# A change to a kernel

A Trainium2 kernel in raw Bass. Each change is traced through the code before it is run; then its result is given, and at the end why.

## The inputs

From the reference program:

~~~python
D_MODEL = 1024
BATCH = 1
SEQ = 256
DEPTH = 2
GRID_W = 64
CTX_LEN = 256
D_MIX = 1024
HEAD_DIM = 64
EPS = 1e-6
A_GROUPS = 4
A_WIDTH = A_GROUPS * HEAD_DIM
CHUNK = 128
B_HEADS = 8
B_KV_HEADS = 2
B_GROUP = B_HEADS // B_KV_HEADS
B_WIDTH = B_HEADS * HEAD_DIM
B_KV_WIDTH = B_KV_HEADS * HEAD_DIM
Q_BLOCK = 128
ATTN_SCALE = HEAD_DIM ** -0.5
ROPE_THETA = 10000.0
HALF_ROT = HEAD_DIM // 2
ROPE_FREQS = HALF_ROT // 2
C_HEADS = 4
C_WIDTH = C_HEADS * HEAD_DIM
M_CHUNK = 128
F_BIAS_LO = 3.0
F_BIAS_HI = 6.0
SPLIT_SIZES = (A_WIDTH, A_WIDTH, A_WIDTH,
               B_WIDTH, B_KV_WIDTH, B_KV_WIDTH, B_WIDTH,
               C_WIDTH, C_WIDTH, C_WIDTH, C_WIDTH, C_WIDTH, 4 * C_HEADS)
D_IN = 3 * A_WIDTH + 2 * B_WIDTH + 2 * B_KV_WIDTH + 5 * C_WIDTH + 4 * C_HEADS
N_MIXERS = 2
N_A_LAYERS = (DEPTH + 1) // 2
N_B_LAYERS = DEPTH // 2
ATTN_SCALE_2 = HEAD_DIM ** -0.5
A_DILATED = ((128, 1), (512, 4), (2048, 16))
A_N_GROUPS = 3
B_HEADS_2 = D_MODEL // HEAD_DIM
def setup_inputs(seed=0):
    out = dict(first_inputs(seed))
    for name, value in second_inputs(seed + 1).items():
        if name != "x":
            out[name + "_2"] = value
    return out
def setup_inputs(seed=0):
    import zlib
    import numpy as np
    out = dict(_drawn_inputs(seed))
    spreads = {}
    factors = {'b_ada': 4.506,
     'g_norm': 5.502,
     'b_s': 8.0,
     'g_q': 8.0,
     'g_k': 8.0,
     'g_head': 8.0,
     'norm_mix_2': 8.0,
     'norm_ffn_2': 4.813,
     'rel_bias_2': 4.696,
     'a_q_norm_2': 8.0,
     'a_k_norm_2': 8.0,
     'b_f_bias_2': 8.0,
     'b_q_norm_2': 8.0,
     'b_k_norm_2': 8.0,
     'router_group_b_2': 7.751,
     'router_expert_b_2': 8.0}
    for name, (base, spread) in spreads.items():
        noise = np.random.default_rng([zlib.crc32(name.encode()), seed]).standard_normal(out[name].shape)
        drawn = base * np.exp(spread * noise) if base else spread * noise
        out[name] = __import__('jax').numpy.asarray(drawn.astype(out[name].dtype))
    for name, factor in factors.items():
        out[name] = (out[name] * factor).astype(out[name].dtype)
    return out
~~~

## The kernel

This version passes the check below. Parts that the changes do not touch are left out, as marked.

~~~python
from contextlib import ExitStack
import numpy as np
import concourse.bass as bass
from concourse import mybir
F32 = mybir.dt.float32
F32R = mybir.dt.float32r
ALU = mybir.AluOpType
ACT = mybir.ActivationFunctionType
AX = mybir.AxisListType
D = 1024
KB = D // 128
T = 4
LAT = (2, 3)
HD = 64
EPS = 1e-6
NEG = -1e30
ROWS_EARLY, ROWS_LATE = 6, 21
EARLY_BEFORE, LATE_BEFORE = 10, 20
X_BLOCK1, X_MOE = 6, (10, 14)
D_IN = 3344
AU, AV, AZ, BQ, BK, BV, BZ, CQ, CK, CV, CO, CZ, CG = 0, 256, 512, 768, 1280, 1408, 1536, 2048, 2304, 2560, 2816, 3072, 3328
RING = 6
SLOT = 2048
GELU = 0.7978845608028654
N_EXP = 16
CONV = 3
FF = 256
PLACES = ((0,), (0, 1), (1,), (1,))
SMALLEST, FIRST_SMALL = 3, 3
EXPERTS = [(s, e) for e in range(4) for s in (1, 0, 2, 3)]
MOE_UNITS = [(x, t) for x, (s, _) in enumerate(EXPERTS) for t in PLACES[s]]
MOE_ITEMS = [(0, 0), (0, 1)] + [it for x in range(1, N_EXP) for it in ((x, 0), (x, 1), (x - 1, 2))] + [(N_EXP - 1, 2)]
R_HOT, R_G16, R_LOGITS = 72, 192, 256
CHUNKS = [(3072, 3344), (1024, 1536), (512, 1024), (0, 512), (2048, 2560), (2560, 3072), (1536, 2048)]
CTX_LAST = [(3328, 3344), (1280, 1536), None, None, (2304, 2560), (2560, 2816), None]
CTX_PRODUCTS = [(3216, 3344)] + CTX_LAST[1:]
VC, VCC, VC2, VG, VNM, VNF, VBS = 0, 8, 16, 24, 40, 56, 72
NVA = 80
K_ID, K_J, K_U, K_L, K_MU, K_ML, K_ONE, K_COS, K_SIN, K_W4, K_EPS, K_D1, K_D2, K_D3, K_H, K_SIDES, K_SUM = \
    0, 128, 256, 384, 512, 640, 768, 896, 1024, 1152, 1156, 1157, 1165, 1168, 1192, 1208, 1210
NK = 1230
HANKEL = 384
DILATION = ((128, 1), (512, 4), (2048, 16))
MODS_BEHIND = ({0: (('ada', 0, 4),), 1: (('ada', 0, 5), ('ada', 1, 0)), 2: (('ada', 1, 1),), 3: (('ada', 1, 2), ('ada', 1, 3)), 4: (('ada', 1, 4), ('ada', 1, 5))},
               {1: (('ada2', 0, 4),), 2: (('ada2', 0, 5),)})
MODS_AHEAD_OF_OUTPUTS = 3
FIRST_MODS = (0, 2, 1, 3)
# ... lines 48 to 54 stand in the diff
SIDE_CHUNK = (6, 5)
EVICT_BY = ((0, 512, ACT.Gelu_apprx_tanh), (512, 768, ACT.Silu), (1536, 2048, ACT.Silu), (2816, 3072, ACT.Sigmoid), (3072, 3328, ACT.Silu))
def evict_parts(lo, hi):
    cuts = sorted({lo, hi} | {x for a, b, _ in EVICT_BY for x in (a, b) if lo < x < hi})
    return [(a, b, ([f for x, y, f in EVICT_BY if x <= a and b <= y] + [ACT.Copy])[0]) for a, b in zip(cuts, cuts[1:])]
def max_steps(group):
    t0, blocks, _ = group
    return [(t, a) for t in range(2) for a in range(2)] if blocks == 4 else [(None, a) for a in range(2)]
def ring_items():
    items = []
    def chunk(kind, layer, lo, hi):
        for half in range(2):
            items.append((kind, layer, lo, hi, half))
    for half in range(2):
        for c in FIRST_MODS[2 * half:2 * half + 2]:
            chunk("ada", 0, c * 512, c * 512 + 512)
        items.append(("win", 0, *CHUNKS[0], half))
    for n in range(len(CHUNKS)):
        if n + 1 < len(CHUNKS):
            items.append(("win", 0, *CHUNKS[n + 1], 0))
        for kind, layer, c in MODS_BEHIND[0].get(n, ()):
            chunk(kind, layer, c * 512, c * 512 + 512)
        if n + 1 < len(CHUNKS):
            items.append(("win", 0, *CHUNKS[n + 1], 1))
    for c in MODS_DURING[0]:
        chunk("ada2", 0, c * 512, c * 512 + 512)
    for n in range(2):
        chunk("wout", 0, n * 512, n * 512 + 512)
    chunk("ada2", 0, MODS_AHEAD_OF_OUTPUTS * 512, MODS_AHEAD_OF_OUTPUTS * 512 + 512)
    for n, (lo, hi) in enumerate(CHUNKS):
        chunk("win", 1, lo, hi)
        for kind, layer, c in MODS_BEHIND[1].get(n, ()):
            chunk(kind, layer, c * 512, c * 512 + 512)
    for c in MODS_DURING[1]:
        chunk("ada2", 0, c * 512, c * 512 + 512)
    for n in range(2):
        chunk("wout", 1, n * 512, n * 512 + 512)
    for half in range(2):
        for g in range(3):
            for part in range(3):
                lo = g * 3072 + part * 1024 + half * 512
                chunk("awin", 0, lo, lo + 512)
                if 3 * g + part in MODS_DILATED[half]:
                    layer, c = MODS_DILATED[half][3 * g + part]
                    chunk("ada2", layer, c * 512, c * 512 + 512)
        for c in MODS_BEHIND_DILATED[half]:
            chunk("ada2", 1, c * 512, c * 512 + 512)
    for half in range(2):
        for n in range(2):
            items.append(("awout", 0, n * 512, n * 512 + 512, half))
    items.append(("moe", 0))
    items.append(("bwf", 0))
    for c in range(6):
        chunk("bwin", 0, c * 512, c * 512 + 512)
        if c in MODS_FORGET:
            layer, ch = MODS_FORGET[c]
            chunk("ada2", layer, ch * 512, ch * 512 + 512)
    for half in range(2):
        for n in range(2):
            items.append(("bwout", 0, n * 512, n * 512 + 512, half))
    items.append(("moe", 1))
    return items
def build(nc, A, out):
    es = ExitStack()
    with es:
# ... lines 120 to 180 left out
        WB = [split(f"WB_{i}", 2048, at).rearrange("p (c s n) -> p c s n", c=2, s=2)
              for i, at in enumerate((gr_at, pt_at + 4 * 1024))]
# ... lines 183 to 190 left out
        ps = es.enter_context(nc.psum_tensor("ps", [128, 4096], F32))[:, :]
        hankel = nc.dram_tensor("hankel", [2, 3, 48, HANKEL], F32).ap()
        def bank(b, lo=0, hi=512):
            return ps[:, b * 512 + lo:b * 512 + hi]
# ... lines 195 to 221 left out
        def S(name):
            if name not in sem:
                sem[name] = es.enter_context(nc.semaphore(name))
            return sem[name]
# ... lines 226 to 229 left out
        for name in ("const_in", "rows_in", "rows_late", "x_in", "oh_in", "chain_dve", "chain_act", "pe_freed", "dve_freed",
                     "vec_T", "vec_cols", "silu_e", "silu_done", "ada_sums", "ada_cols", "mods_done",
# ... lines 232 to 246 left out
            def at(self, name):
                return self.n.get(name, 0)
# ... lines 249 to 252 left out
        for n, it in enumerate(flat):
# ... lines 254 to 259 left out
        for n, it in enumerate(flat):
            per_slot[n % RING] += 2 if it[0] == "moe" and it[3] < 2 else 1
            fills.append(per_slot[n % RING])
        def dma_item(sp, n):
# ... lines 264 to 268 left out
            else:
                kind, layer, lo, hi, half = it
                w = A[{"ada": "w_ada", "ada2": "w_ada_2", "win": "w_in", "wout": "w_out", "awin": "a_w_in_2",
# ... lines 272 to 277 left out
        for n, it in enumerate(flat):
            kind = it[0]
            if kind == "ada":
# ... lines 281 to 283 left out
            if kind == "ada2":
# ... lines 285 to 327 left out
        ADA_ORDER = [(0, ch) for ch in FIRST_MODS] + [it[1:] for n in range(7) for it in MODS_BEHIND[0].get(n, ())]
        def ada_index(l, ch):
            return ADA_ORDER.index((l, ch))
# ... lines 331 to 367 left out
        def _(sp):
# ... lines 369 to 381 left out
            def late_rows():
# ... lines 383 to 391 left out
                for a, name in enumerate(("a_q_norm_2", "a_k_norm_2", "b_q_norm_2", "b_k_norm_2")):
# ... lines 393 to 397 left out
            while n < len(flat):
# ... lines 399 to 417 left out
                if part < 2:
                    d4 = slot(n).rearrange("p (k w n) -> p k w n", k=4, w=2)
                    for w, name in enumerate(("w_gate_2", "w_up_2")):
# ... lines 421 to 464 left out
        def released_block(q):
            ch, k = q // 8, q % 8
            return ("b_used", 7 * ch + k + 1) if k < 7 else ("proj", mixer_units(ch))
        def mixer_units(ch):
            first = "awin" if ch < 18 else "bwin"
            at = [m for m, it in enumerate(flat) if it[0] == first][0]
            return units_at[at] + 2 * (ch if ch < 18 else ch - 18)
# ... lines 472 to 486 left out
        ident_r, causal, both = rounded[:, 0:128], [rounded[:, 128:256], rounded[:, 256:384]], rounded[:, 384:400]
# ... lines 488 to 498 left out
        def row_steps(l):
            return [(g, t, a) for g, group in enumerate(GROUPS[l]) for t, a in max_steps(group)]
# ... lines 501 to 507 left out
        def forget_chunks():
            return [(kind, 1024 * a + 512 * h, (FQT[:, 4 * h:4 * h + 4, :], FKT[:, 4 * h:4 * h + 4, :],
                                                 FV[:, :, h, 64:1088].rearrange("p t (h n) -> p t h n", h=8)[:, :, :, 0:64])[a])
                    for a, kind in enumerate("qkv") for h in range(2)]
# ... lines 512 to 541 left out
        def act_block2(act, c, link, norm, transposed_rows, evict, from_dve, rstd_small, exponentials, row_sums, row_logs, gate_rows_out, s_):
# ... lines 543 to 563 left out
            def qkv(item_kind, chunks, first, gain, beside=None):
# ... lines 565 to 582 left out
                for n, (kind, _, dst) in enumerate(chunks):
# ... lines 584 to 625 left out
            def forget_attention():
                for p in range(8):
                    row_sums(p, 8, NM2, RS2, [(i, lo, hi, 16 * i + 2 * p + t) for i in range(2)
                                              for t, (lo, hi) in enumerate(((0, 128), (128, 384)))])
                row_logs(RS2)
                gate_rows_out(1)
                for p in range(8):
                    x = exponentials(p, 384)
                    for i in range(2):
                        for b, cols in enumerate((slice(0, 256), slice(256, 384))):
# ... lines 636 to 651 left out
            def moe(i):
# ... lines 653 to 703 left out
                for x, (s, e) in enumerate(EXPERTS):
# ... lines 705 to 708 left out
                                      ).then_inc(S("moe_exp"), 1)
                    for u, n in us[:-1]:
                        gate(u, n)
                    u, n = us[-1]
                    if x + 1 < N_EXP:
                        high(MOE_ITEMS.index((x + 1, 1)), (0,))
                    if s == SMALLEST:
                        act.wait_ge(S("moe_gu"), n)
                        s_.activation(low_products(x), bank(u)[0:64, :], ACT.Copy).then_inc(S("moe_low"), 1)
                    else:
                        gate(u, n)
                    if x + 1 < N_EXP:
                        high(MOE_ITEMS.index((x + 1, 1)), (1,))
                    if s == SMALLEST:
                        act.wait_ge(S("moe_sum"), 4 * i + e + 1)
                        gate(u, n)
                    high(MOE_ITEMS.index((x, 2)))
                    for u, n in us:
                        act.wait_ge(S("moe_T"), n)
                        s_.activation(HP[:, 0, 256 * u:256 * u + 256], bank(u, 0, 256), ACT.Copy
                                      ).then_inc(S("moe_hT"), 1)
                    if x + 2 < N_EXP:
                        high(MOE_ITEMS.index((x + 2, 0)))
                    if x == FIRST_SMALL - 3:
                        act.wait_ge(S("x_lo"), 2 * i + 2)
                        link(s_.activation(XD[:, :, 0:64], XP[:, 1, :, 192:256].bitcast(F32), ACT.Copy))
                        s_.activation(XD[:, :, 64:128], XP[:, 0, :, 192:256].bitcast(F32), ACT.Copy).then_inc(S("x_small"), 1)
            transposed_rows(LAT, lambda s: A2[:, 0, 0, :], lambda s: M2[:, 0, 0:8], dst=XR)
            act.wait_ge(S("gains"), 1)
            entrance("awin", dilated_chunks(0), 0, 3)
            for half in range(2):
                qkv("awin", dilated_chunks(half), 9 * half, 0)
                dilated_attention(half)
            gate_rows_out(1)
            moe(0)
            norm(LAT, lambda s: A2[:, 1, 0, :], lambda s: M2[:, 1, 0:8], dst=XR)
            act.wait_ge(S("pv"), c.at("units"))
            entrance("bwin", forget_chunks(), 18, 5)
            for t in range(2):
                evict(FL[:, 16 * t:16 * t + 16], lambda b: b[:, 0:16])
            def log_sigmoid():
                act.wait_ge(S("lf_abs"), 1)
                link(s_.activation(BB[:, 0:32], BB[:, 0:32], ACT.Exp, scale=-1.0))
                s_.activation(BB[:, 0:32], BB[:, 0:32], ACT.Ln, bias=ones[:, 0:1]).then_inc(S("lf_ln"), 1)
            qkv("bwin", forget_chunks(), 18, 2, log_sigmoid)
            forget_attention()
            moe(1)
        def dve_block2(dve, c, invert_rstd, link, to, tt, ts, from_act, from_pe, ada_ops, feed_forward_scale, mods, norm, row_max, split_max, columns_of, out_proj, v):
            def split_x(n, half):
                dve.wait_ge(S("y_hi"), 2 * n + half - 1)
                ks = slice(4 * half, 4 * half + 4)
                tt(YP[:, 1, ks], XR[:, ks], YP[:, 0, ks].bitcast(F32), ALU.subtract).then_inc(S("y_lo"), 1)
            def low_of(item_kind, chunks, first, n, k):
                if n == len(chunks):
                    return
                q = 8 * (first + n) + k
                w, _ = block_weights(item_kind, 0, chunks, k, n)
                b = block_slot(q)
                dve.wait_ge(S("b_hi"), q + 1)
                tt(b[:, 1], w, b[:, 0].bitcast(F32), ALU.subtract).then_inc(S("b_lo"), 1)
            def entrance(item_kind, chunks, first, x):
                for half in range(2):
                    split_x(x, half)
                    for k in (2 * half, 2 * half + 1):
                        low_of(item_kind, chunks, first, 0, k)
            def qkv(item_kind, chunks, first, mod={}, beside={}):
# ... lines 775 to 783 stand in the diff
                        for t in range(2):
                            dve.wait_ge(S("evict"), c.up("evict"))
                            ins = v.reduce_sum(hs[:, 8 * t:8 * t + 8],
                                               Ef[:, 512 * t:512 * t + 512].rearrange("p (h d) -> p h d", h=8), AX.X)
                            if t == 0:
                                link(ins)
                        to("d2a", ins)
                    elif before:
                        c.up("evict", 2)
                    if n == len(chunks):
                        assert before == "v"
                        break
                    if n > 3 and n - 3 in mod:
                        columns_of("ada2", *mod[n - 3], bank(7, 0, 8) if item_kind == "bwin" else bank(6 + c.at("ada") % 2, 0, 8))
                    if n in mod:
                        ops = ada_ops("ada2", *mod[n])
                    low(n, 4)
                    low(n, 5)
                    if before in ("q", "k"):
                        from_act()
                        link(v.reciprocal(hr[:, 0:16], hr[:, 0:16]))
                        x = PTf[:, 0:1024].rearrange("p (h d) -> p h d", h=16)
                        to("d2p", tt(x, x, bc(hr[:, 0:16], HD), ALU.mult))
                    low(n, 6)
                    low(n, 7)
                    for k in range(4):
                        low(n + 1, k)
                    if n in beside:
                        beside[n]()
                    if n in mod:
                        for _ in ops:
                            pass
                    before = chunks[n][0]
            def first_max(mx, hot, x, w):
                link(v.reduce_max(mx, x, AX.X))
                link(tt(hot, x, bc(mx, 4), ALU.is_equal))
                link(tt(hot, hot, rows(K[:, K_W4:K_W4 + 4], 2), ALU.mult))
                link(v.reduce_max(w, hot, AX.X))
                link(tt(hot, hot, bc(w, 4), ALU.is_equal))
            def shift_logits():
                for i in range(2):
                    x = R[:, 56 + 160 * i:216 + 160 * i].rearrange("p (k n) -> p k n", k=KB)
                    link(tt(x, RW[:, i], bc(M2[:, i, 24:32], 20), ALU.mult))
                    link(v.reduce_sum(C_E[i], x.rearrange("p k n -> p n k"), AX.X))
            def moe(i):
                for k in range(1, KB, 2):
                    dve.wait_ge(S("xs_T"), c.up("xs_T", 2))
                    ts(XT[:, k, 256:512], bank(k, 256, 512), A2[:, i, 1, k:k + 1], op0=ALU.mult).then_inc(S("xt_dve"), 1)
                first = index[("moe", i, 0, 0)]
                def low_rows(t):
                    dve.wait_ge(S("xs_hi"), 2 * i + t + 1)
                    tt(XSL[:, t], XSF[:, t], XSH[:, t].bitcast(F32), ALU.subtract).then_inc(S("xs_lo"), 1)
                def first_low():
                    for k in range(4):
                        cols = slice(512 * k, 512 * k + 512)
                        if k % 2:
                            dve.wait_ge(S("w_hi"), 96 * i + k // 2 + 1)
                        else:
                            dve.wait_ge(S("w0_hi"), 2 * i + k // 2 + 1)
                        tt(WP[:, 1, 1, cols], slot(first)[:, cols], WP[:, 1, 0, cols].bitcast(F32), ALU.subtract
                           ).then_inc(S("w_lo" if k % 2 else "w0_lo"), 1)
                def low(m, halves=range(2)):
                    b = WP[:, (m + 1) % CONV]
                    for h in halves:
                        cols = slice(1024 * h, 1024 * h + 1024)
# ... lines 849 to 949 left out
                if i == 0:
                    for n in range(3):
                        columns_of("ada2", 1, MODS_BEHIND_DILATED[1][n], bank(6, 256 + 8 * n, 264 + 8 * n))
                    mods("ada2", 1)
# ... lines 954 to 957 left out
                for x, (s, e) in enumerate(EXPERTS):
# ... lines 959 to 1022 left out
            def dilated_attention(half):
                chunks = MODS_BEHIND_DILATED[half]
                columns_of("ada2", *MODS_DILATED[half][6], bank(6 + c.at("ada") % 2, 0, 8))
                ops = (op for ch in chunks for op in ada_ops("ada2", 1, ch))
# ... lines 1027 to 1042 left out
                columns_of("ada2", *MODS_DILATED[half][8], bank(5, 0, 8))
                if half == 0:
                    feed_forward_scale(0)
                for u in range(12):
                    p, g = u // 3, u % 3
                    if g == 2 and p < 3:
                        dilated_shift(p + 1, 5 - p % 2)
                    if u + 4 < 12:
                        dilated_row_step(u + 4)
                    if g == 1 and p < 3:
                        maxima(p + 1)
                    next(ops, None)
                    if g == 0 and p > 0:
                        finals(4 * half + p - 1, bank(4 + (p - 1) % 2))
                    if half == 0 and u >= 8:
                        low_of("awin", dilated_chunks(1), 9, 0, u - 8)
                    c.up("pv")
                    next(ops, None)
                    if half == 1 and 1 <= u < 5:
                        pair_low(u - 1)
                    if half == 1 and u in (6, 9):
                        pair_low(2 + u // 3)
                    if half == 1 and 7 <= u < 11:
                        out_low(2 * u - 14)
                        out_low(2 * u - 13)
                finals(4 * half + 3, bank(5))
                if half == 1:
                    pair_low(6)
                    for q in range(8, 16):
                        out_low(q)
                    pair_low(7)
                for _ in ops:
                    pass
                if half == 0:
                    dve.wait_ge(S("ada_cols"), c.at("ada") + 3)
                    for n, ch in enumerate(chunks):
                        columns_of("ada2", 1, ch, bank(6, 8 * n, 8 * n + 8))
            def first_inverted(t):
                if t == 2:
                    invert_rstd([2])
            def forget_attention():
                nm = NM2.rearrange("p (i q t) -> p q i t", i=2, t=2)
                def out_high(q):
                    it, w, hi, _ = out_block("bwout", q)
                    item_ready(dve, it)
                    v.tensor_copy(hi, w).then_inc(S("wo_hi"), 1)
                for p in range(8):
                    row_step(p, 8, nm[:, p])
                    out_high(p)
                for q in range(8, 12):
                    out_high(q)
                dve.wait_ge(S("row_log"), c.up("row_log"))
                link(tt(NM2, NM2, RS2, ALU.subtract))
                split_max(NM2)
                dve.wait_ge(S("max_T"), c.up("max_T"))
                scores0 = UNITS_BLOCK1 + 24
                def shift_of(p):
                    if p >= 2:
                        dve.wait_ge(S("scores"), scores0 + p - 1)
                    at = K_D3 + 3 * p
                    tt(SHIFT2[:, p % 2].rearrange("p (c q) -> p c q", c=3), rows(bank(6, 0, 128), 3), bc(K[:, at:at + 3], 128), ALU.mult
                       ).then_inc(S("shift_rows"), 1)
                def out_of(p):
                    dve.wait_ge(S("pv"), c.at("pv"))
                    dve.wait_ge(S("o_hi"), 8 + p + 1)
                    to("o_used", tt(YP[:, 1, p], bank(4 + p % 2, 0, 256), YP[:, 0, p].bitcast(F32), ALU.subtract))
                shift_of(0)
                for p in range(8):
# ... lines 1111 to 1117 stand in the diff
                        out_of(p - 1)
                    c.up("pv")
                out_of(7)
            norm(LAT, lambda s: A2[:, 0, 0, :], lambda s: M2[:, 0, 0:8], dst=XR)
            entrance("awin", dilated_chunks(0), 0, 1)
            for half in range(2):
                qkv("awin", dilated_chunks(half), 9 * half, MODS_DILATED[half])
                dilated_attention(half)
            shift_logits()
            out_proj(LAT, lambda t: 0, first_inverted)
            moe(0)
            norm(LAT, lambda s: A2[:, 1, 0, :], lambda s: M2[:, 1, 0:8], dst=XR)
            entrance("bwin", forget_chunks(), 18, 2)
            dve.wait_ge(S("evict"), c.up("evict", 2))
            f = FL.rearrange("p (t h) -> p t h", t=2)
            link(tt(f, f, rows(FB, 2), ALU.add))
            to("lf_abs", v.scalar_tensor_tensor(BB[:, 0:32], FL, -1.0, FL, ALU.mult, ALU.max))
            def log_sigmoid():
                dve.wait_ge(S("lf_ln"), 1)
                link(v.tensor_scalar(LF, FL, 0.0, -1.0, ALU.min, ALU.mult))
                to("lf", tt(LF, LF, BB[:, 0:32], ALU.add))
            def sums_of_log_sigmoid():
                dve.wait_ge(S("cums"), 1)
                link(v.tensor_copy(CUM, bank(6, 384, 416).rearrange("p (t h) -> p t h", t=2)))
                link(v.memset(NCUM.bitcast(F32), 0.0))
                cums = bank(6, 0, 384)[0:16, :]
                link(v.tensor_copy(NCUM[0:16, :], cums))
                to("cums_sb", tt(NCUM[32:48, :], cums, NCUM[0:16, :].bitcast(F32), ALU.subtract))
            qkv("bwin", forget_chunks(), 18, MODS_FORGET, beside={0: log_sigmoid, 2: sums_of_log_sigmoid})
            forget_attention()
            out_proj(LAT, lambda t: 0, first_inverted)
            moe(1)
        def pe_block2(pe, c, mm, tp, keep_warm, ada, norm_by_tile, unit, project, from_dve, head, max_rows_transposed, row_bank, gate_rows, out_proj, gate_sets):
            gate_sets[0] = 1
            def passes(dst, x, w, start, stop_):
                for n, (a, b) in enumerate(((0, 0), (0, 1), (1, 0))):
                    ins = mm(dst, x(a), w(b), start=(start and n == 0), stop=(stop_ and n == 2))
                return ins
            def qkv(item_kind, chunks, first, x, mod={}, beside={}):
                before = None
                summed = [m + 2 for m in mod if m + 2 < len(chunks)]
                tokens = [[YP[:, :, :, 128 * t:128 * t + 128] for t in range(2)] for _ in chunks]
                if item_kind == "awin":
                    for n in range(3, 9):
                        tokens[n] = [YP[:, :, :, t:256:2] for t in range(2)]
                for n in range(len(chunks)):
                    us = [c.up("proj") - 1 for _ in range(2)]
                    pe.wait_ge(S("evict"), us[1] - 3)
                    for k in range(8):
                        q = 8 * (first + n) + k
                        if n == 0 and k % 4 == 0:
                            pe.wait_ge(S("y_lo"), 2 * x + k // 4 - 1)
                        pe.wait_ge(S("b_lo"), q + 1)
                        b = block_slot(q)
                        for t in range(2):
                            ins = passes(bank(us[t] % 4), lambda s: tokens[n][t][:, s, k],
                                         lambda s: b[:, s], k == 0, k == 7)
                            if k == 7:
                                ins.then_inc(S("proj"), 1)
                        if k < 7:
                            ins.then_inc(S("b_used"), 1)
                        if k == 2 and n in beside:
                            beside[n]()
                        if k == 5 and before in ("q", "k"):
                            pe.wait_ge(S("o_used"), c.at("o_used"))
# ... lines 1183 to 1190 left out
                        if k == 5 and n in summed:
                            ada(1, bank(7, 0, 8) if item_kind == "bwin" else None)
# ... lines 1193 to 1216 left out
            def moe(i):
# ... lines 1218 to 1242 left out
                if i == 0:
                    ada(1, bank(6, 256, 264))
# ... lines 1245 to 1255 left out
                for o, terms in ((bank(3, 0, 4), ((ones, 0), (ones, 1))), (bank(3, 4, 8), ((tri[0], 0),)),
                                 (bank(3, 8, 12), ((ones, 0), (tri[0], 1)))):
                    for n, (a, t) in enumerate(terms):
# ... lines 1259 to 1261 left out
                if i == 0:
                    for n in range(1, 3):
                        ada(1, bank(6, 256 + 8 * n, 264 + 8 * n))
# ... lines 1265 to 1404 left out
            def dilated_attention(half):
# ... lines 1406 to 1460 left out
                    o, sums = bank(4 + p % 2, 0, 256), bank(4 + p % 2, 256, 512)
                    for kb in range(2):
                        for to in (o, sums):
                            for i in range(2):
                                at = 64 * (2 * p + i)
                                weights = DV[:, kb, g, at:at + 64] if to is o else ones[:, 0:64]
                                if g == 0:
                                    lo, hi = ((0, 256), (256, 384))[kb]
                                    ins = mm(to[head(i), 128 * kb:256], weights, PB2[:, u % 2, i, lo:hi],
                                             start=(kb == 0 and to is o), stop=False)
                                else:
                                    ins = mm(even_odd(to[head(i), :])[:, kb], weights, PB2[:, u % 2, i, 128 * kb:128 * kb + 128],
                                             start=False, stop=(g == 2 and kb == 1 and to is sums))
                    ins.then_inc(S("pv"), 1)
                probs0 = c.up("probs", 12) - 12
                used0 = c.up("o_used", 4) - 4
                pe.wait_ge(S("rounded"), 2)
                def maxima_transposed(p, at):
                    pe.wait_ge(S("max_rows"), c.up("max_rows"))
                    for n, o in ((0, lambda t: bank(at, 128 * t, 128 * t + 128)[0:33, :]),
                                 (3, lambda t: even_odd(bank(at, 256, 512)[0:33, :])[:, t])):
                        for t in range(2):
                            col = 2 * n + t
                            ins = tp(o(t), DM[p % 2][:, col:col + 33])
                    ins.then_inc(S("max_T"), 1)
                for u in range(4):
                    rows_of(u)
                maxima_transposed(0, 4)
                ada(1, bank(5, 0, 8))
                for u in range(12):
                    p, g = u // 3, u % 3
                    if u >= 2:
                        pe.wait_ge(S("probs"), probs0 + u - 1)
                    if half == 1 and u == 9:
                        keep_warm(2, 2 * (u % 2))
                    if g == 0:
                        pe.wait_ge(S("shift_rows"), c.up("shift_rows"))
                    scores_of(u)
                    if g == 2 and p < 3:
                        if p > 0:
                            pe.wait_ge(S("o_used"), used0 + p)
                        maxima_transposed(p + 1, 5 - p % 2)
                    if u > 0:
                        values_of(u - 1)
                    if u + 4 < 12:
                        rows_of(u + 4)
                values_of(11)
                if half == 0:
                    for n in range(3):
                        ada(1, bank(6, 8 * n, 8 * n + 8))
            def forget_attention():
                def rows_of(p):
                    def bias(b):
                        for i in range(2):
                            hot = both[:, 2 * p + i:2 * p + i + 1].to_broadcast([128, 128])
                            mm(bank(b + i, 0, 384), hot, NCUM, start=False, stop=False)
                            for lo in (0, 256):
                                ins = mm(bank(b + i, lo, lo + 128), ident_r, causal[0], start=False, stop=(lo == 256))
                        return ins
                    row_scores(FQT, FKT, p, p, 8, bias, True)
                def scores_of(p):
                    def bias(b):
                        for i in range(2):
                            for lo in (0, 256):
                                mm(bank(b + i, lo, lo + 128), ident_r, causal[1], start=False, stop=False)
# ... lines 1526 to 1532 stand in the diff
                    if p >= 2:
                        pe.wait_ge(S("o_used"), used0 + p - 1)
                    o = bank(4 + p % 2)
                    for kb, (lo, hi) in enumerate(((0, 256), (256, 384))):
                        for i in range(2):
                            at = 128 * (2 * (p % 4) + i) + 64
                            ins = mm(o[head(i), 128 * kb:256], FV[:, kb, p // 4, at:at + 64], PB2[:, p % 2, i, lo:hi],
                                     start=(kb == 0), stop=(kb == 1))
                    ins.then_inc(S("pv"), 1)
                probs0 = c.up("probs", 8) - 8
                used0 = c.up("o_used", 8) - 8
                pe.wait_ge(S("rounded"), 5)
                for p in range(8):
                    rows_of(p)
                sums0 = c.at("row_sum") - 8
                for p in range(2):
                    pe.wait_ge(S("row_sum"), sums0 + p + 5)
                    scores_of(p)
                pe.wait_ge(S("row_sum"), sums0 + 7)
                gate_rows([M2[:, 1, 16:24]])
                pe.wait_ge(S("row_sum"), sums0 + 8)
                keep_warm(5, 7)
                keep_warm(1, 7, 384)
                max_rows_transposed(6)
                keep_warm(1, 7)
                for p in range(8):
                    if p >= 2:
                        pe.wait_ge(S("probs"), probs0 + p - 1)
                        scores_of(p)
                    pe.wait_ge(S("shift_rows"), c.up("shift_rows"))
                    shifted_scores(p, p)
                    if p > 0:
                        values_of(p - 1)
                values_of(7)
            assert c.at("o_used") == OUTPUTS_BLOCK1, c.at("o_used")
            pe.wait_ge(S("mods_done"), 3)
            norm_by_tile(LAT, before_sum=3, before_last=12, before_chunks=3)
            for half in range(2):
                qkv("awin", dilated_chunks(half), 9 * half, 1, MODS_DILATED[half])
                dilated_attention(half)
            out_part("awout", M2[:, 0, 16:24], lambda n: pe.wait_ge(S("o_lo"), n))
            moe(0)
            norm_by_tile(LAT, before_sum=6, before_last=4, before_chunks=1)
            n = index[("bwf", 0)]
            for t in LAT:
                def gates_of(b):
                    item_ready(pe, n)
                    w = slot(n)[:, 0:KB * 16].rearrange("p (k n) -> p k n", k=KB)
                    for k in range(KB):
                        ins = mm(b[:, 0:16], XR[:, k, 128 * (t - 2):128 * (t - 1)], w[:, k, :],
                                 start=(k == 0), stop=(k == KB - 1))
                        if k % 4 == 1:
                            keep_warm(1, 7, 256)
                    return ins
                unit(gates_of)
            def sums_of_log_sigmoid():
                pe.wait_ge(S("lf"), 1)
                for lo in (0, 128):
                    mm(bank(6, lo, lo + 128)[0:16, :], LF[:, 0:16], tri[0], start=True, stop=True)
                mm(bank(6, 256, 384)[0:16, :], LF[:, 0:16], ones, start=True, stop=False)
                mm(bank(6, 256, 384)[0:16, :], LF[:, 16:32], tri[0], start=False, stop=True)
                mm(bank(6, 384, 400), tri[0], LF[:, 0:16], start=True, stop=True)
                mm(bank(6, 400, 416), ones, LF[:, 0:16], start=True, stop=False)
                mm(bank(6, 400, 416), tri[0], LF[:, 16:32], start=False, stop=True).then_inc(S("cums"), 1)
            qkv("bwin", forget_chunks(), 18, 2, MODS_FORGET, beside={1: sums_of_log_sigmoid})
# ... lines 1598 to 1624 left out
        def _(pool):
# ... lines 1626 to 1651 left out
            for l in range(2):
# ... lines 1653 to 1658 left out
                if l == 0:
                    pool.wait_ge(S("ada_cols"), 3)
# ... lines 1661 to 1673 left out
        def _(act):
# ... lines 1675 to 1838 left out
            def block1(l):
# ... lines 1840 to 1875 left out
                for k, (lo, hi) in enumerate(CHUNKS):
# ... lines 1877 to 1936 left out
        def _(dve):
# ... lines 1938 to 1969 left out
            def ada_ops(kind, l, ch):
                a_ = c.up("ada_dve")
                assert kind == "ada2"
                sides = ((0, 16),)
                for half in range(2):
                    n = index[(kind, l, ch * 512, ch * 512 + 512, half)]
# ... lines 1976 to 1990 left out
            def ada_cols():
                if pending:
                    kind, l, ch, a, b = pending.pop()
                    dve.wait_ge(S("ada_cols"), a + 1)
                    src = b.rearrange("p (s j) -> p s j", s=2)
                    if kind == "ada":
                        link(tt(M1[:, l, :, 4 * ch:4 * ch + 4], src,
                                rows(VB[:, l * 24 + 4 * ch:l * 24 + 4 * ch + 4], 2), ALU.add))
                    else:
                        link(tt(M2[:, l, 4 * ch:4 * ch + 4], src[:, 0, :],
                                VD[:, l * 48 + 4 * ch:l * 48 + 4 * ch + 4], ALU.add))
            def ada_copy(l, ch):
                a = ada_index(l, ch)
                dve.wait_ge(S("ada_used"), 2 * a + 2)
                to("ada_rows_sb", v.tensor_copy(ada_copy_at(a), ada_rows_at(a)))
            def ada_sums(flushes, chunks):
                dve.wait_ge(S("ada_cols0"), flushes)
                for l, ch in chunks:
                    ins = tt(M1[:, l, :, 4 * ch:4 * ch + 4], ada_cols_at(ada_index(l, ch)).rearrange("p (s j) -> p s j", s=2),
                             rows(VB[:, l * 24 + 4 * ch:l * 24 + 4 * ch + 4], 2), ALU.add)
                to("ada_sums_done", ins)
            def mods(kind, l):
                ada_cols()
                if kind == "ada":
# ... lines 2015 to 2153 left out
            def some(pieces, n):
                for _ in range(n):
                    next(pieces, None)
# ... lines 2157 to 2168 left out
            def row_max(o, bank_, x):
# ... lines 2170 to 2172 left out
                for n, src in enumerate(parts):
# ... lines 2174 to 2183 left out
            def columns_of(kind, l, ch, b):
                pending.append((kind, l, ch, c.up("ada") - 1, b))
                ada_cols()
            def attention_block1(l, gate_exponents):
                groups, chunks, steps = GROUPS[l], MODS_DURING[l], row_steps(l)
                ops = (op for ch in chunks for op in ada_ops("ada2", 0, ch))
# ... lines 2190 to 2218 left out
                for g, (_, blocks, _) in enumerate(groups):
                    for kb in range(blocks):
                        if 8 + u < len(steps):
                            step(8 + u)
                        next(ops, None)
                        if u == 4 and len(steps) > 8:
                            columns_of("ada2", 0, chunks[0], bank(5, 0, 8))
# ... lines 2226 to 2235 left out
                        next(ops, None)
# ... lines 2237 to 2239 left out
                for _ in ops:
                    pass
                for n in range(done, len(chunks)):
                    columns_of("ada2", 0, chunks[n], bank(6 + n % 2, 0, 8))
# ... lines 2244 to 2274 left out
            def block1(l):
# ... lines 2276 to 2302 left out
                def first_layer_projected(L):
                    for k in range(len(CHUNKS)):
# ... lines 2305 to 2310 left out
                        if k == 6:
                            mods("ada", 1)
# ... lines 2313 to 2346 left out
                def second_layer_projected(L):
                    chunk_gates, heads_qk, rows_v, heads_m = gates(1), qk_norm(1), layer_norm_v(L), heads_of_mlstm()
                    sums, mod8, mod9 = sums_and_gated_values(L), ada_ops("ada2", 0, 4), ada_ops("ada2", 0, 5)
                    for k in range(len(CHUNKS)):
                        for j in range(8):
# ... lines 2352 to 2358 left out
                            if k == 2:
                                if j == 7:
                                    columns_of("ada2", 0, MODS_AHEAD_OF_OUTPUTS, bank(6, 0, 8))
# ... lines 2362 to 2369 left out
                            if k == 5:
                                some(rows_v, (2, 1, 1, 0, 0, 0, 0, 0)[j])
                                some(sums, (0, 0, 1, 0, 1, 2, 2, 1)[j])
                                if j == 7:
                                    for n in range(2):
                                        columns_of("ada2", 0, 4 + n, bank(7 - n, 0, 8))
# ... lines 2376 to 2411 left out
                if l == 1:
                    mods("ada2", 0)
# ... lines 2414 to 2457 left out
                if l == 0:
                    for kb in range(4, 8):
                        low(kb)
                    all_of(ada_ops("ada2", 0, MODS_AHEAD_OF_OUTPUTS))
# ... lines 2462 to 2545 left out
            dve_block2(dve, c, invert_rstd, link, to, tt, ts, from_act, from_pe, ada_ops, feed_forward_scale, mods, norm, row_max, split_max, columns_of, out_proj, v)
        @block.tensor
        def _(pe):
# ... lines 2549 to 2562 left out
            def ada(sides, to=None):
                a, n = c.up("ada") - 1, c.up("ada_dve")
                pe.wait_ge(S("dve_freed"), 2 * n)
                to = bank(6 + a % 2, 0, 8) if to is None else to
                for s in range(sides):
                    for j in range(4):
                        ins = mm(to[:, 4 * s + j:4 * s + j + 1], ada2_acc(n)[:, 128 * j:128 * j + 128],
                                 ones[:, 0:1], start=True, stop=True)
                ins.then_inc(S("ada_cols"), 1)
            def ada_rows(l, ch):
                a = ada_index(l, ch)
                if a >= 7:
                    pe.wait_ge(S("ada_rows_sb"), a - 2)
                for half in range(2):
                    n = index[("ada", l, 512 * ch, 512 * ch + 512, half)]
# ... lines 2578 to 2583 left out
            def ada_row_cols(chunks):
# ... lines 2585 to 2587 left out
                for l, ch in chunks:
                    a = ada_index(l, ch)
# ... lines 2590 to 2640 left out
            def project(b, t, its, lo, hi, width, kk=4, lhs=lambda kb, t: XT[:, kb, 128 * t:128 * t + 128], blocks=range(KB)):
                for half, n in enumerate(its):
# ... lines 2643 to 2711 left out
            def attention_block1(l):
                groups, chunks = GROUPS[l], MODS_DURING[l]
                units = [(g, kb) for g, (_, blocks, _) in enumerate(groups) for kb in range(blocks)]
# ... lines 2715 to 2737 left out
                def values(u):
                    g, kb = units[u]
                    _, blocks, kv = groups[g]
                    pe.wait_ge(S("probs"), probs0 + u + 1)
                    if kb == 0 and g > 0:
                        pe.wait_ge(S("o_used"), c.up("o_used"))
                    for i in range(2):
                        ins = mm(bank(4)[head(i), :], P[:, kb, BV + 64 * kv:BV + 64 * kv + 64], PB[u % 2][:, 512 * i:512 * i + 512],
                                 start=(kb == 0), stop=(kb == blocks - 1))
                    ins.then_inc(S("pv"), 1)
# ... lines 2748 to 2760 left out
                for u, (g, kb) in enumerate(units):
# ... lines 2762 to 2774 left out
                    if u == 4 and len(steps) > 8:
                        ada(1, bank(5, 0, 8))
                    if u == 6 and len(steps) > 8:
                        max_rows_transposed(5)
                    if u > 0:
                        values(u - 1)
                values(len(units) - 1)
                keep_warm(1, 0)
                pe.wait_ge(S("o_used"), c.up("o_used"))
                for n in range(1 if len(steps) > 8 else 0, len(chunks)):
                    ada(1, bank(6 + n % 2, 0, 8))
            def gate_rows(cols):
                for s, col in enumerate(cols):
# ... lines 2788 to 2906 left out
            def block1(l):
# ... lines 2908 to 2932 left out
                for k, (lo, hi) in enumerate(CHUNKS):
# ... lines 2934 to 2939 left out
                    if l == 1 and k in (1, 3, 4):
                        ada(1, bank(7 if k == 3 else 6, 0, 8))
# ... lines 2942 to 2948 left out
                z_rows = list(enumerate(q for q in range(8) if q % 4 >= 2 or l == 0))
# ... lines 2950 to 3018 left out
            pe_block2(pe, c, mm, tp, keep_warm, ada, norm_by_tile, unit, project, from_dve, head, max_rows_transposed, row_bank, gate_rows, out_proj, gate_sets)
def constants():
# ... lines 3021 to 3032 left out
        for half, at in ((0, s // 64), (1, s % 64)):
# ... lines 3034 to 3046 left out
    for i in (0, 64):
        for j in range(8):
            k[i + j, K_D1 + j] = k[i + 8 + j, K_D1 + j] = 1
        for block, t in enumerate((0, 1, 1)):
# ... lines 3051 to 3054 left out
    for g, (window, dil) in enumerate(DILATION):
# ... lines 3056 to 3078 left out
~~~

## The check

Each version is built for the chip and then run in the instruction-level simulator with its race detector on. The run must end, and the outputs must be finite and agree with the reference within bounds. A version can fail by a data race, a semaphore race, a deadlock, NaN or inf, wrong values, a read of memory that it has not written, or a refusal by the build. The simulator fills memory that was never written with NaN and refuses most reads of bytes that still belong to an earlier tile.

## Change 1, to the kernel above

~~~diff
--- before.py
+++ after.py
@@ -48,7 +48,7 @@
 MODS_DURING = ((0, 1, 2), (6, 7))
 MODS_DILATED = ({2: (0, 8), 4: (0, 9), 6: (0, 10), 8: (0, 11)}, {2: (1, 3), 4: (1, 6), 6: (1, 7), 8: (1, 8)})
 MODS_BEHIND_DILATED = ((0, 1, 2), (4, 5, 9))
-MODS_FORGET = {2: (1, 10), 5: (1, 11)}
+MODS_FORGET = {4: (1, 10), 5: (1, 11)}
 GROUPS = ([(2, 4, 0), (2, 4, 1), (0, 2, 0), (0, 2, 1)], [(2, 4, 0), (2, 4, 1)])
 UNITS_BLOCK1 = 20
 OUTPUTS_BLOCK1 = 6
@@ -775,9 +775,7 @@
                 ops = iter(())
                 def low(n, k):
                     low_of(item_kind, chunks, first, n, k)
-                    if k >= 4:
-                        next(ops, None)
-                        next(ops, None)
+                    next(ops, None)
                 before = None
                 for n in range(len(chunks) + 1):
                     if before in ("q", "k"):
@@ -1111,7 +1109,8 @@
                     if p < 7:
                         shift_of(p + 1)
                     if p == 1:
-                        columns_of("ada2", *MODS_FORGET[5], bank(7, 0, 8))
+                        for n, ch in enumerate(MODS_FORGET.values()):
+                            columns_of("ada2", *ch, bank(7, 8 * n, 8 * n + 8))
                     if p < 4:
                         out_high(12 + p)
                     if p > 0:
@@ -1526,7 +1525,8 @@
                     unshifted_scores(FQT, FKT, p, p, bias)
                 def values_of(p):
                     if p == 0:
-                        ada(1, bank(7, 0, 8))
+                        for n in range(len(MODS_FORGET)):
+                            ada(1, bank(7, 8 * n, 8 * n + 8))
                     pe.wait_ge(S("probs"), probs0 + p + 1)
                     if p == 0:
                         pe.wait_ge(S("gate_rows_sb"), 6)
~~~

### Trace

1. Hunks in order.
   - `MODS_FORGET` becomes `{4: (1, 10), 5: (1, 11)}`. It feeds the ring order and the `mod` argument of both `qkv` functions.
   - `low` in DVE `qkv` steps `ops` once on every call, instead of twice for k >= 4.
   - DVE `forget_attention`, p == 1, calls `columns_of` twice, on bank 7 columns 0:8 and 8:16.
   - PE `values_of(0)` calls `ada` twice, into the same two ranges of bank 7.

2. Ring. `ring_items` emits bwin0..bwin4, ada2(1,10), bwin5, ada2(1,11). DVE sets `ops = ada_ops("ada2", *mod[n])` at n = 4 and n = 5, so it consumes in that order. `low(5, 0..3)` reads bwin5 half 0, which lies four items after bwin4 half 0 and within `RING = 6`. Its slot last held bwin3 half 0, an already consumed chunk. No cycle appears.

3. Stepping of `ops`. In a trip with a mod, the calls are `low(n,4..7)` and `low(n+1,0..3)`: eight steps, as the old 4 x 2. For n = 5, `low_of` returns early for n+1 = 6, but `next(ops, None)` still runs. The drain `for _ in ops: pass` finishes any remainder. In the dilated phase the steps spread the same way, and block q order is unaffected. The body of `ada_ops` is partly left out, but its order is kept.

4. Do the counts of sums match? On PE, `summed` takes m + 2 < 6: 4 + 2 = 6 and 5 + 2 = 7 both fail, so bwin `qkv` has no `ada`. On DVE, `n - 3 in mod` needs n = 7 or 8, while the loop breaks at 6, so it has no `columns_of`. Both move to attention: two `ada` calls against two `columns_of`, in order (1,10), (1,11). Counts agree.

5. Do two unfinished accumulators fit? `ada2_acc(n)` is defined in unseen lines. Half 1 of the dilated phase drains three chunks (4, 5, 9) before PE's `ada` calls in `moe(0)`, so three can be outstanding there. Whether the address of the older one is reused during forget attention is not printed. PE's wait `dve_freed >= 2 * n` covers each sum's own accumulation.

6. Are M2 columns 40:44 needed sooner? `gate_rows` uses `M2[:, 1, 16:24]` and `shift_logits` uses 24:32. The printed uses do not touch 40:48 before p == 1.

7. Bank 7, PE side. At loop p = 1, PE runs `shifted_scores(1)` and then `values_of(0)`. The first `ada` issues four matmuls into columns 0:4, the last with `.then_inc(S("ada_cols"), 1)`: say the count becomes a+1. The second `ada` waits only for `dve_freed`, met since the DVE drained its chunk in `qkv`. It then writes columns 8:12 of bank 7 immediately. No PE wait between them names a DVE read.

8. Bank 7, DVE side. The first `columns_of` pushes a pending entry and calls `ada_cols()`: `dve.wait_ge(S("ada_cols"), a + 1)`, then `tt(M2..., src[:, 0, :], ...)` reads bank 7 columns 0:4. That wait is met by the first `ada` alone. The second sum's count a+2 is awaited only after this read has been issued.

9. Does an earlier DVE wait cover the second `ada`? Before p == 1, DVE has executed `shift_of(2)`, which waits `scores >= scores0 + 1`, a point before `values_of(0)`. `out_of(0)`, with its `pv` wait, comes after the `columns_of` lines. At p = 0 there is no `out_of`. Nothing closes it.

10. Do disjoint columns help? The Trainium skill's page "PSUM — Partial Sum Buffer" says a TensorE write and a VectorE read in one bank and quadrant at once collide even at disjoint columns, and that guarding must go by bank. Both accesses span all 128 partitions of bank 7. By contrast, half 0 of the dilated phase packs three sums in bank 6 but first executes `dve.wait_ge(S("ada_cols"), c.at("ada") + 3)`. The new place has no such wait.

11. Weighing. Ring order, counts and column destinations close. The unordered pair is DVE's read of bank 7 columns 0:4 against PE's second `ada` writing columns 8:12. Values would probably be right in the simulator, since columns differ, and no deadlock is seen. The forecast is a PSUM bank conflict reported by the race detector at `values_of(0)`.

Verdict before the run: it fails with a data race (chance of passing: 8 in 100).

### Result

The version failed with a data race.

~~~text
PsumBankConflict: PSUM bank conflict (core 0): DVE READ(ps) and the earlier PE WRITE(ps) both use PSUM bank 7, partitions 0-31, and nothing orders them: the earlier instruction is PE instruction #5503 and engine DVE is only synchronized with PE instructions through #5499.
Prior Instruction I-14297 :  PE Matmult out=[dt.float32@ps_set+3595:[[4096, 128], [1, 1]]] in=[dt.float32@K_set+768:[[1230, 128], [1, 1]], dt.float32@acc_set+384:[[2048, 128], [1, 128]]] start_tensor_calc=True stop_tensor_calc=True tile_size=(128, 128) tile_position=(0, 0)  update:S[ada_cols]++1
Current Instruction I-7086 : DVE TensorTensor wait:S[ada_cols]>=23 out=[dt.float32@M2_set+88:[[96, 128], [1, 4]]] in=[dt.float32@ps_set+3584:[[4096, 128], [1, 4]], dt.float32@VD_set+88:[[96, 128], [1, 4]]] op=AluOpType.add  update:S[chain_dve]++1
~~~

## Trying a fix

Steps 7 to 10 found it. PE #5499 ends the first `ada`; #5503 ends the second, at ps 3595, bank 7 column 11. DVE I-7086 reads from 3584 after only `ada_cols` >= 23. It needs 24, the wait that the half 0 drain has for its own sums.

~~~diff
--- before.py
+++ after.py
@@ -1110,4 +1110,5 @@
                         shift_of(p + 1)
                     if p == 1:
+                        dve.wait_ge(S("ada_cols"), c.at("ada") + len(MODS_FORGET))
                         for n, ch in enumerate(MODS_FORGET.values()):
                             columns_of("ada2", *ch, bank(7, 8 * n, 8 * n + 8))
~~~

The DVE counter stands at 22 there, so the new wait asks for 24, the increment on #5503; both reads then follow both sums. PE reaches the second `ada` needing only `shift_rows` for p = 1, already given, and finished accumulators, so no cycle appears. The matmul's `acc_set+384` with a row of 2048 suggests four accumulator slots, enough for two open sums. A fault in left-out lines, hidden so far, is the remaining risk. Chance of passing: 90 in 100.

The patched version passed the check.

The run confirms that waiting for both sums closes the reported conflict, with no deadlock; the patched version was not run on a chip. The patch cures the fault and keeps every part of the change. It gives up only the overlap of the first read with the second sum, which was the fault. That four accumulator slots exist was a guess at left-out lines. The printed lines show no further place to mend.

## Why change 1 failed

The deciding rule is on the Trainium skill's page "PSUM — Partial Sum Buffer": order accesses of two engines by bank and quadrant, not by column. Before the change, `MODS_FORGET` had keys 2 and 5. Chunk 10 was summed inside `qkv`, and `values_of(0)` ran a single `ada`, so the wait inside `columns_of` covered all of it. On a chip, if the accesses overlap in time, the page gives `PSUM_COLLISION` and mostly wrong read data.

The trace in hindsight. Steps 7 to 10 decided it, and they hold. The recount agrees: eight steps of `ops`, two sums against two `columns_of`, and `scores0 + 1` in the last wait on PE before the reads. Step 5 left accumulator reuse open because `ada2_acc` stands in left-out lines. The patched version keeps the same two pending sums and passes, so reuse does no damage in the simulator. The ring order of step 2 is borne out in the same way.

To carry over. When a change packs several TensorE results into one PSUM bank, check that each VectorE or ScalarE access to the same bank and quadrant is ordered against every one of those writes. Either the access waits for the write, or the write waits for the access. A wait for the count of the access's own columns leaves the later writes unordered.
